# A change to a kernel

A Trainium2 kernel in raw Bass. Each change is traced through the code before it is run; then its result is given, and at the end why.

## The inputs

From the reference program:

~~~python
D_MODEL = 1024
BATCH = 1
SEQ = 1024
DEPTH = 1
MIX_WIDTH = D_MODEL // 2
HG_KEY_DIM = 128
HG_HEADS = MIX_WIDTH // HG_KEY_DIM
HG_VAL_DIM = MIX_WIDTH // HG_HEADS
HG_KEY_WIDTH = HG_HEADS * HG_KEY_DIM
HG_WIDTH = HG_HEADS * HG_VAL_DIM
HG_CHUNK = 64
DIFF_HEAD_DIM = 64
DIFF_HEADS = MIX_WIDTH // (2 * DIFF_HEAD_DIM)
DIFF_QK_WIDTH = DIFF_HEADS * 2 * DIFF_HEAD_DIM
DIFF_V_WIDTH = DIFF_HEADS * 2 * DIFF_HEAD_DIM
Q_BLOCK = 128
IN_WIDTH = 2 * HG_KEY_WIDTH + 2 * HG_WIDTH + 2 * DIFF_QK_WIDTH + 2 * DIFF_V_WIDTH + 2 * D_MODEL
RMS_EPS = 1e-6
kernel_name = "hybrid_hgrn2_diffattn_gated_block"
_drawn_inputs = setup_inputs
def setup_inputs(seed: int = 0) -> dict:
    key = jax.random.key(seed)
    ks = jax.random.split(key, 20)
    f32 = jnp.float32
    n = lambda k, shape, s: jax.random.normal(k, shape, f32) * s
    return {
        "x": n(ks[0], (BATCH, SEQ, D_MODEL), 1.0),
        "c": n(ks[1], (BATCH, D_MODEL), 1.0),
        "w_ada": n(ks[2], (DEPTH, D_MODEL, 3 * D_MODEL), D_MODEL ** -0.5),
        "b_ada": n(ks[3], (DEPTH, 3 * D_MODEL), 0.01),
        "g_pre": 1.0 + n(ks[4], (DEPTH, D_MODEL), 0.02),
        "g_post": 1.0 + n(ks[5], (DEPTH, D_MODEL), 0.02),
        "w_in": n(ks[6], (DEPTH, D_MODEL, IN_WIDTH), D_MODEL ** -0.5),
        "lb_logits": n(ks[7], (DEPTH + 1, HG_KEY_WIDTH), 0.5),
        "hg_norm_gain": 1.0 + n(ks[8], (DEPTH, HG_WIDTH), 0.02),
        "lambda_q1": n(ks[9], (DEPTH, DIFF_HEAD_DIM), 0.1),
        "lambda_k1": n(ks[10], (DEPTH, DIFF_HEAD_DIM), 0.1),
        "lambda_q2": n(ks[11], (DEPTH, DIFF_HEAD_DIM), 0.1),
        "lambda_k2": n(ks[12], (DEPTH, DIFF_HEAD_DIM), 0.1),
        "diff_norm_gain": 1.0 + n(ks[13], (DEPTH, DIFF_V_WIDTH), 0.02),
        "w_branch_a": n(ks[14], (DEPTH, HG_WIDTH, D_MODEL), HG_WIDTH ** -0.5),
        "w_branch_b": n(ks[15], (DEPTH, DIFF_V_WIDTH, D_MODEL), DIFF_V_WIDTH ** -0.5),
        "w_out": n(ks[16], (DEPTH, D_MODEL, D_MODEL), D_MODEL ** -0.5),
    }
def setup_inputs(seed=0):
    import zlib
    import numpy as np
    out = dict(_drawn_inputs(seed))
    spreads = {}
    factors = {'b_ada': 3.826,
     'g_pre': 3.243,
     'g_post': 13.595,
     'hg_norm_gain': 31.342,
     'lambda_q1': 27.691,
     'lambda_k1': 41.558,
     'lambda_k2': 37.352,
     'diff_norm_gain': 38.007,
     'lambda_q2': 8.0}
    for name, (base, spread) in spreads.items():
        noise = np.random.default_rng([zlib.crc32(name.encode()), seed]).standard_normal(out[name].shape)
        drawn = base * np.exp(spread * noise) if base else spread * noise
        out[name] = __import__('jax').numpy.asarray(drawn.astype(out[name].dtype))
    for name, factor in factors.items():
        out[name] = (out[name] * factor).astype(out[name].dtype)
    return out
~~~

## The kernel

This version passes the check below. Parts that the changes do not touch are left out, as marked.

~~~python
from contextlib import ExitStack
import numpy as np
import concourse.bass as bass
from concourse import mybir
ALU = mybir.AluOpType
ACT = mybir.ActivationFunctionType
AX_X = mybir.AxisListType.X
F32 = mybir.dt.float32
F32R = mybir.dt.float32r
I32 = mybir.dt.int32
P = 128
D = 1024
S = 1024
KT = D // P
NT = S // P
HALF = 512
HEADS = 4
MIX = 512
LEVELS = [1, 2, 4, 8, 16, 32, 64]
EPS = 1e-6
LAM_INIT = 0.8 - 0.6 * 1.0
NEG = -1e30
BIG = 2.0 ** 64
DOWN = 2.0 ** -8
UP = 2.0 ** 16
RS = 2.0 ** -12
OVER = P / (RS * 2.0 ** 128)
RS_HALF = 2.0 ** -6
HEAD_KINDS = ["f", "q", "i", "hg", "dq", "dk", "dv", "dg"]
BASE = {"q": 0, "f": 512, "i": 1024, "hg": 1536, "dq": 2048, "dk": 2560, "dv": 3072, "dg": 3584,
        "ma": 4096, "mb": 5120}
SLOTS = 2 * len(HEAD_KINDS)
ROUNDS = HEADS + 2
TILES = ROUNDS * SLOTS // 2
BY_DVE = {"hg", "dq", "dk", "dg"}
def kind_of(j):
    r, k = divmod(j, len(HEAD_KINDS))
    if r < HEADS:
        return HEAD_KINDS[k], BASE[HEAD_KINDS[k]] + P * r
    name = "ma" if r == HEADS else "mb"
    return name, BASE[name] + P * k
def dve_reads(g):
    return sum(kind_of(n // 2)[0] in BY_DVE for n in range(g))
def units(r, s, v):
    out = []
    a = r - 1
    att = 0 <= a < HEADS
    rec = r < HEADS
    if v == 0:
        if att and 2 <= s <= 9:
            out.append(("pv", a, s - 2))
        if att and s <= 7:
            out.append(("qk", a, s))
        if att and 1 <= s <= 8:
            out.append(("tr", a, 2 * (s - 1)))
        if rec:
            out += {8: [("lev", r, 4)], 9: [("lev", r, 6)], 10: [("lev", r, 8)], 11: [("vt", r, 1)], 12: [("kt", r, 1)],
                    13: [("st", r, 1)], 14: [("dvt", r, 0), ("o", r, 1)], 15: [("ssa", r, 1)]}.get(s, [])
        if att and s in (11, 12):
            out.append(("ssb", a, s - 11))
    else:
        if att and 5 <= s <= 8:
            out.append(("tr", a, 2 * (s - 1) + 1))
        if rec:
            out += {4: [("lev", r, 0)], 5: [("lev", r, 1)], 6: [("lev", r, 2)], 7: [("lev", r, 3)],
                    8: [("lev", r, 5)], 9: [("lev", r, 7)], 10: [("vt", r, 0)], 11: [("kt", r, 0)],
                    12: [("st", r, 0)], 13: [("o", r, 0)], 14: [("dvt", r, 1), ("ssa", r, 0)]}.get(s, [])
        if r >= HEADS and (r, s) != (HEADS, 0):
            out.append(("br", 0, SLOTS * (r - HEADS) + s - 1))
    return out
def all_units():
    out = [u for r in range(ROUNDS) for s in range(SLOTS) for v in range(2) for u in units(r, s, v)]
    return out + [("br", 0, 2 * SLOTS - 1)]
ORDER = all_units()
AT = {u: n for n, u in enumerate(ORDER)}
BANK_Y = {"ssa": "act", "pv": "act", "vt": "act", "kt": "act", "o": "act", "lev": "dve", "st": "dve", "br": "dve"}
BANK_X = {"tr": "act", "dvt": "act", "ssb": "act"}
O_SPLITS = {(HEADS - 1, 14): [(0, 0), (0, 2)], (HEADS - 1, 15): [(0, 1)], (HEADS, 0): [(0, 3), (0, 4)],
            (HEADS, 10): [(1, 0)], (HEADS, 11): [(1, 1)], (HEADS, 12): [(1, 2)], (HEADS, 13): [(1, 3)],
            (HEADS, 14): [(1, 4)]}
FINISH_A = [[(1, 3), (1, 4)]] * (HEADS - 1) + [[(0, 15), (1, 0)]]
FINISH_B = [(1, 13), (1, 14)]
ROOT_A = [[(1, 3), (1, 3)]] * (HEADS - 1) + [[(0, 15), (1, 0)]]
def at_end(r, s, plan):
    return [(h, n) for h in range(HEADS) for n in range(2)
            for dr, ds in [(plan[h] if isinstance(plan[0], list) else plan)[n]] if (h + dr, ds) == (r, s)]
def before(u, names):
    return sum(x[0] in names for x in ORDER[:AT[u]])
def y_act(u):
    return before(u, [k for k, e in BANK_Y.items() if e == "act"])
def y_dve(u):
    return before(u, [k for k, e in BANK_Y.items() if e == "dve"])
def x_act(u):
    return before(u, list(BANK_X))
def build(nc, x, c, w_ada, b_ada, g_pre, g_post, w_in, lb_logits, hg_norm_gain, lambda_q1, lambda_k1,
          lambda_q2, lambda_k2, diff_norm_gain, w_branch_a, w_branch_b, w_out, out):
    ctx = ExitStack()
    with ctx:
        BLOCK = 4096
        START = 16512
        def block_at(name, at, n=1, dt=F32, shape=None):
            return nc.alloc_sbuf_tensor_at(name, shape or [P, n * 1024], dt, offset=START + int(at * BLOCK))
# ... lines 103 to 116 left out
        st = block_at("st", 35)
# ... lines 118 to 120 left out
        Y_AT = [34, 36, 37, 39, 40, 41, 42, 43]
# ... lines 122 to 141 left out
        WO_AT = [38, 48, 49, 26, 27, 28, 29, 47]
# ... lines 143 to 146 left out
        def small(name, n, dt=F32):
            t = nc.alloc_sbuf_tensor_at(name, [P, n], dt, offset=small_at[0])
            small_at[0] += 4 * ((n + 7) // 8 * 8)
            return t
# ... lines 151 to 155 left out
        def col(n):
            used[0] += n
            return cols[:, used[0] - n:used[0]]
# ... lines 159 to 161 left out
        VECS = used[0]
# ... lines 163 to 168 left out
        f64_, f128_ = col(16), col(8)
        lam_sum, lam_exp, neg_lam = col(2), col(2), col(1)
        mx, nm, den, rden, c1 = col(2), col(4), col(4), col(2), col(1)
        ss_o, r_o, t_o = col(NT), col(NT), col(1)
# ... lines 173 to 176 left out
        lam_in = block_at("lam_in", 47, 1, F32, [P, 4, 64])
# ... lines 178 to 183 left out
        sig = f2
        pj = [ctx.enter_context(nc.psum_tensor(f"pj{n}", [P, HALF], F32)) for n in range(2)]
        sp = ctx.enter_context(nc.psum_tensor("sp", [P, 2, 1024], F32))
        bx = ctx.enter_context(nc.psum_tensor("bx", [P, HALF], F32))
        by = ctx.enter_context(nc.psum_tensor("by", [P, HALF], F32))
        def sem(name):
            return ctx.enter_context(nc.semaphore(name))
# ... lines 191 to 193 left out
        s_lam = sem("s_lam")
# ... lines 195 to 214 left out
        s_lamd = sem("s_lamd")
# ... lines 216 to 220 left out
        s_pa = sem("s_pa")
        s_pd = sem("s_pd")
        s_unit = {n: sem("s_u_" + n) for n in ("ssa", "pv", "tr", "ssb", "vt", "lev", "kt", "dvt", "st", "o", "br", "qk")}
        s_ya = sem("s_ya")
        s_yd = sem("s_yd")
# ... lines 226 to 236 left out
        s_oah = sem("s_oah")
# ... lines 238 to 263 left out
        s_ysum = sem("s_ysum")
# ... lines 265 to 270 left out
        def tr_count(tiles):
            h, i = divmod(tiles, NT)
            return 12 * h + i + max(0, i - 4)
        def rms_a(h):
            return stage if h < HEADS - 1 else k
        def h_part(n):
            half, kk = divmod(n, KT)
            return kk, slice(kk * S + half * HALF, kk * S + (half + 1) * HALF)
        def h_low(eng, n):
            _, ks = h_part(n)
            eng.wait_ge(s_htmp, n + 1)
            eng.wait_ge(s_hhi, n + 1)
            eng.tensor_tensor(h_lo[:, ks], h_tmp[n % 4][:, :], h_hi[:, ks].bitcast(F32), ALU.subtract).then_inc(s_h[n % 2], 1)
        @block.sync
        def _(sp_):
            def load_w(j):
                _, base = kind_of(j)
                if j >= 2:
                    sp_.wait_ge(s_wlo, j - 1)
                sp_.dma_start(w_raw[j % 2][:, :].rearrange("p (k n) -> p k n", k=KT),
                              w_in_v[:, :, base:base + P]).then_inc(s_w[j % 2], 16)
            def load_wb(m):
                b, mm = divmod(m, KT)
                if m:
                    sp_.wait_ge(s_wblo, m)
                else:
                    sp_.wait_ge(s_yd, y_dve(("st", HEADS - 1, 0)))
                src = (w_branch_a if b == 0 else w_branch_b)[0].rearrange("(k p) n -> p k n", p=P)
                sp_.dma_start(wb_raw[:, :].rearrange("p (k n) -> p k n", k=HEADS),
                              src[:, :, mm * P:(mm + 1) * P]).then_inc(s_wb, 16)
            for t in range(NT):
                sp_.dma_start(x_in[:, t * D:(t + 1) * D], x_v[t * P:(t + 1) * P, :]).then_inc(s_xl[t], 16)
                if t == 1:
                    row = 0
                    for v in (c, b_ada, g_pre, g_post, hg_norm_gain, diff_norm_gain, lb_logits):
                        rows = v.rearrange("a (k p) -> (a k) p", p=P)
                        sp_.dma_start(vec_rows[row:row + rows.shape[0], :], rows).then_inc(s_small, 16)
                        row += rows.shape[0]
            for kt_ in range(KT):
                if kt_ in (2, 3):
                    load_w(kt_ - 2)
                sp_.dma_start(ada[:, kt_ * 2 * D:(kt_ + 1) * 2 * D],
                              w_ada[0, kt_ * P:(kt_ + 1) * P, 0:2 * D]).then_inc(s_ada[kt_], 16)
            for j in range(TILES):
                if j >= 2:
                    load_w(j)
                if 2 <= j <= 4:
                    if j == 2:
                        for n in range(2):
                            sp_.wait_ge(s_h[n], KT)
                    for kt_ in range(3 * (j - 2), min(3 * (j - 1), KT)):
                        sp_.dma_start(ada_g[:, kt_ * D:(kt_ + 1) * D],
                                      w_ada[0, kt_ * P:(kt_ + 1) * P, 2 * D:3 * D]).then_inc(s_agl, 16)
                r, kk = divmod(j, 8)
                if j >= HEADS * 8:
# ... lines 326 to 348 left out
        def _(pool):
            def select(t, view, pattern, base, mult, fill, op=ALU.is_ge):
                pool.affine_select(out=view, in_=view, compare_op=op, fill=fill, base=base,
                                   pattern=pattern, channel_multiplier=mult).then_inc(s_const, 1)
                done[0] += 1
            done = [0]
            for t, v in [(ident, 0.0), (causal, 0.0), (ones, 1.0)] + [(m, 1.0) for m in masks]:
                pool.memset(t[:, :], v).then_inc(s_const, 1)
                done[0] += 1
            pool.wait_ge(s_const, done[0])
            select(ident, ident[:, :], [[-1, P]], 0, 1, 1.0, ALU.not_equal)
            select(causal, causal[:, :], [[-1, P]], 0, 1, NEG)
            for g, m in zip(LEVELS, masks):
                view = m[:, :].rearrange("p (b j) -> p b j", j=g)
                select(m, view, [[-2 * g, 64 // g], [0, g]], 0, 1, 0.0)
            pool.wait_ge(s_const, done[0])
            for g, m in zip(LEVELS, masks):
                view = m[:, :].rearrange("p (b j) -> p b j", j=g)
                select(m, view, [[2 * g, 64 // g], [0, g]], g - 1, -1, 0.0)
            for j in range(TILES):
                if j == 2:
                    for n in range(1, 2 * KT, 2):
                        h_low(pool, n)
                pool.wait_ge(s_w[j % 2], 16 * (j // 2 + 1))
                if j >= 2:
                    pool.wait_ge(s_proj, 2 * (j - 1))
                pool.tensor_copy(w_hi[j % 2][:, :], w_raw[j % 2][:, :]).then_inc(s_whi, 1)
                pool.wait_ge(s_whi, j + 1)
                pool.tensor_tensor(w_lo[j % 2][:, :], w_raw[j % 2][:, :], w_hi[j % 2][:, :].bitcast(F32),
                                   ALU.subtract).then_inc(s_wlo, 1)
        N_IDENT = 10 + 1
        N_CONST = 10 + 2 + 7 + 7
        @block.tensor
        def _(pe):
            def unit_start(u):
                if u[0] in BANK_X:
                    if x_act(u):
                        pe.wait_ge(s_xa, x_act(u))
                elif u[0] in BANK_Y:
                    if y_act(u):
                        pe.wait_ge(s_ya, y_act(u))
                    if y_dve(u):
                        pe.wait_ge(s_yd, y_dve(u))
            def unit(u):
# ... lines 393 to 463 left out
                elif name == "br":
# ... lines 465 to 468 left out
                    for h4 in range(HEADS):
# ... lines 470 to 473 left out
                        last = pe.matmul(by[:, :], wl, o_hi[b][:, os_], start=False, stop=(h4 == HEADS - 1))
                last.then_inc(s_unit[name], 1)
            pe.wait_ge(s_const, N_IDENT)
            pe.wait_ge(s_small, 7 * 16)
            pe.transpose(bx[:, 0:VECS], vec_rows[0:VECS, :], ident[0:VECS, 0:VECS]).then_inc(s_vect, 1)
            pe.wait_ge(s_const, N_CONST)
            for n in range(2 * KT):
                kk, half = n % KT, n // KT
                pe.wait_ge(s_xn, 4 * (half + 1))
                if n >= 4:
                    pe.wait_ge(s_xt, n - 3)
                if n == KT:
                    pe.wait_ge(s_acc, KT - 1)
                bank = sp[:, (n % 4) // 2, (n % 2) * HALF:(n % 2 + 1) * HALF]
                for t in range(4):
                    last = pe.transpose(bank[:, t * P:(t + 1) * P],
                                        x_in[:, (4 * half + t) * D + kk * P:(4 * half + t) * D + (kk + 1) * P], ident[:, :])
                last.then_inc(s_xtr, 1)
# ... lines 492 to 526 left out
                    last = pe.matmul(pj[g % 2][:, :], wl, h_hi[:, hs], start=False, stop=(kk == KT - 1))
                last.then_inc(s_proj, 1)
            unit(("br", 0, 2 * SLOTS - 1))
            for n in range(KT):
                bank = (bx, by)[n // 4]
                if n == 4:
                    pe.wait_ge(s_ysum, 2 * SLOTS)
                last = pe.matmul(bank[:, (n % 4) * P:(n % 4 + 1) * P], gate_col[:, n:n + 1].to_broadcast([P, P]),
                                 ident[:, :], start=True, stop=True)
            last.then_inc(s_gb, 1)
            for t in range(NT):
                if t >= 2:
                    pe.wait_ge(s_y2f, t - 1)
# ... lines 540 to 547 left out
                                             rhs[:, kk * D + n * HALF:kk * D + (n + 1) * HALF],
                                             start=(kk == 0 and lhs is yh and rhs is wo_hi),
                                             stop=(kk == KT - 1 and lhs is yl))
                last.then_inc(s_y2, 1)
        @block.scalar
        def _(act):
            for n, t in enumerate((lambda_q1, lambda_k1, lambda_q2, lambda_k2)):
                act.dma_start(lam_in[:, n, :], t.to_broadcast([P, 64])).then_inc(s_lam, 16)
            act.wait_ge(s_vec, 1)
            act.activation(c_sig, c_col, ACT.Sigmoid).then_inc(s_sigc, 1)
            act.wait_ge(s_lb, 1)
            act.activation(lb, lb_diff, ACT.Sigmoid).then_inc(s_sigc, 1)
            act.activation(one_less_lb, lb_diff, ACT.Sigmoid, scale=-1.0).then_inc(s_sigc, 1)
            for t in range(NT):
                act.wait_ge(s_xl[t], 16)
                if t:
                    act.wait_ge(s_ssx, t)
                act.activation(sq_x[:, :], x_in[:, t * D:(t + 1) * D], ACT.Square,
                               accum_out=ss_x[:, t:t + 1]).then_inc(s_ssx, 1)
            act.wait_ge(s_rx, 1)
            act.activation(r_x, r_x, ACT.Sqrt).then_inc(s_rsq, 1)
            act.wait_ge(s_rx, 2)
            for t in range(NT):
                act.activation(x_in[:, t * D:(t + 1) * D], x_in[:, t * D:(t + 1) * D], ACT.Copy,
                               scale=r_x[:, t:t + 1]).then_inc(s_xn, 1)
            for n in range(2 * KT):
                kk, half = n % KT, n // KT
                act.wait_ge(s_xtr, n + 1)
                act.activation(x_t[:, kk * S + half * HALF:kk * S + (half + 1) * HALF],
                               sp[:, (n % 4) // 2, (n % 2) * HALF:(n % 2 + 1) * HALF], ACT.Copy).then_inc(s_xt, 1)
            act.wait_ge(s_lamd, 1)
            act.activation(lam_exp, lam_sum, ACT.Exp).then_inc(s_lame, 1)
            act.wait_ge(s_mod, 1)
            act.wait_ge(s_xt, 2 * KT)
# ... lines 582 to 585 left out
            def evict(g):
                name, _ = kind_of(g // 2)
                r, s = divmod(g, SLOTS)
                src = pj[g % 2]
                ts = slice((g % 2) * HALF, (g % 2 + 1) * HALF)
                act.wait_ge(s_proj, g + 1)
                if name == "f":
                    if r:
                        act.wait_ge(s_unit["ssa"], 2 * r)
                    act.activation(f[:, ts], src[:, :], ACT.Sigmoid)
                    act.activation(k[:, ts], src[:, :], ACT.Sigmoid, scale=-1.0).then_inc(s_pa, 1)
                elif name == "q":
                    if r:
                        act.wait_ge(s_unit["o"], 2 * r)
                    act.activation(q[:, ts], src[:, :], ACT.Copy).then_inc(s_pa, 1)
                elif name == "i":
                    if r:
                        act.wait_ge(s_oah, 2 * r)
                    act.activation(stage[:, ts], src[:, :], ACT.Copy).then_inc(s_pa, 1)
                elif name == "dv":
                    act.wait_ge(s_unit["vt"], 2 * (r + 1))
                    act.activation(stage[:, ts], src[:, :], ACT.Copy).then_inc(s_pa, 1)
                elif name in ("hg", "dg"):
                    if r:
                        act.wait_ge(s_oah if name == "hg" else s_obh, 2 * r)
                    act.activation((gate_a if name == "hg" else gate_b)[:, ts], src[:, :], ACT.Sigmoid).then_inc(s_pa, 1)
                elif name == "dq":
                    if r:
                        act.wait_ge(s_unit["qk"], 16 * r)
                    else:
                        act.wait_ge(s_agd, KT)
                    for m in range(2):
                        last = act.activation(q_st[m][0:64, ts], src[64 * m:64 * m + 64, :], ACT.Copy)
                    last.then_inc(s_pa, 1)
                elif name == "dk":
                    for m in range(2):
                        act.activation(k_hh[m][0:64, ts], src[64 * m:64 * m + 64, :], ACT.Copy)
                        last = act.activation(k_hh[m][64:P, ts], src[64 * m:64 * m + 64, :], ACT.Copy)
                    last.then_inc(s_pa, 1)
                else:
                    n = g - SLOTS * HEADS
                    if n:
                        act.wait_ge(s_ysum, n)
                    else:
                        act.wait_ge(s_upd, 8 * HEADS)
                    act.activation(sig[:, :], src[:, :], ACT.Sigmoid).then_inc(s_pa, 1)
            def unit(u):
                name, h, n = u
                if name == "qk":
                    i, w = n, (n + 1) * P
                    for m in range(2):
                        no = NT * h + i
                        act.wait_ge(s_max, 2 * no + m + 1)
                        if m == 0 and no >= 2:
                            act.wait_ge(s_unit["tr"], tr_count(no - 1))
                        if m == 1 and i > 0:
                            act.wait_ge(s_comb, no)
                        if m == 1 and i == 0 and h > 0:
                            act.wait_ge(s_obh, 2 * h)
                        dst = p0[i % 2] if m == 0 else p1
                        act.activation(dst[:, 0:w], sp[:, m, 0:w], ACT.Exp, bias=nm[:, 2 * (i % 2) + m:2 * (i % 2) + m + 1],
                                       scale=0.125, accum_out=den[:, 2 * (i % 2) + m:2 * (i % 2) + m + 1]).then_inc(s_exp, 1)
                elif name == "tr":
                    i, half = divmod(n, 2)
                    w = min(4, i + 1 - 4 * half) * P
                    act.wait_ge(s_unit["tr"], before(u, ["tr"]) + 1)
                    if half == 0 and NT * h + i > 0:
                        act.wait_ge(s_unit["pv"], NT * h + i)
                    act.activation(at[:, half * HALF:half * HALF + w], bx[:, 0:w], ACT.Copy).then_inc(s_xa, 1)
                elif name == "pv":
                    act.wait_ge(s_unit["pv"], NT * h + n + 1)
                    act.activation(ob[:, h * S + n * P:h * S + (n + 1) * P], by[:, 0:P], ACT.Copy).then_inc(s_ya, 1)
                elif name == "vt":
                    act.wait_ge(s_unit["vt"], 2 * h + n + 1)
                    act.activation(v_tok[:, n * HALF:(n + 1) * HALF], by[:, :], ACT.Copy).then_inc(s_ya, 1)
                elif name == "dvt":
                    act.wait_ge(s_unit["dvt"], 2 * h + n + 1)
                    act.activation(va_tok[:, n * HALF:(n + 1) * HALF], bx[:, :], ACT.Copy).then_inc(s_xa, 1)
                elif name == "kt":
                    act.wait_ge(s_unit["kt"], 2 * h + n + 1)
                    act.activation(kt[:, n * HALF:(n + 1) * HALF], by[:, :], ACT.Copy).then_inc(s_ya, 1)
                elif name == "o":
                    act.wait_ge(s_unit["o"], 2 * h + n + 1)
                    act.activation(oa[:, h * S + n * HALF:h * S + (n + 1) * HALF], by[:, :], ACT.Copy).then_inc(s_ya, 1)
                    act.wait_ge(s_clipa, 2 * h + n + 1)
                    zs = slice(n * HALF, (n + 1) * HALF)
                    act.activation(k[:, zs], k[:, zs], ACT.Square, scale=DOWN).then_inc(s_sqa, 1)
                elif name == "ssa":
                    act.wait_ge(s_unit["ssa"], 2 * h + n + 1)
                    if h < HEADS - 1 and n == 0:
                        act.wait_ge(s_unit["dvt"], 2 * (h + 1))
                    act.activation(rms_a(h)[:, n * HALF:(n + 1) * HALF], by[:, :], ACT.Copy).then_inc(s_ya, 1)
                elif name == "ssb":
                    act.wait_ge(s_unit["ssb"], 2 * h + n + 1)
                    act.activation(p1[:, n * HALF:(n + 1) * HALF], bx[:, :], ACT.Copy).then_inc(s_xa, 1)
                elif name == "br" and n >= SLOTS and n % 2 == 1:
                    m = (n - SLOTS) // 2
                    act.wait_ge(s_ysum, n + 1)
                    act.activation(y_hi[m][:, :], y[m][:, :], ACT.Copy).then_inc(s_yhi, 1)
            def root(rv, rt, buf, h, n):
                act.wait_ge(rv, 2 * h + n + 1)
                zs = slice(n * HALF, (n + 1) * HALF)
                act.activation(buf[:, zs], buf[:, zs], ACT.Sqrt).then_inc(rt, 1)
            def wb_high(m):
                act.wait_ge(s_wb, 16 * (m + 1))
                if m:
                    act.wait_ge(s_unit["br"], 2 * m)
                act.activation(wb_hi[:, :], wb_raw[:, :], ACT.Copy).then_inc(s_wbhi, 1)
            def o_high(b, n):
                done = (s_oah, s_obh)[b]
                cut = slice(n * S, (n + 1) * S) if n < 3 else slice(3 * S + (n - 3) * HALF, 3 * S + (n - 2) * HALF)
                act.wait_ge(done, 2 * (n + 1) if n < 3 else 4 + n)
                if b == 0 and n in (0, 2):
                    act.wait_ge(s_unit["o"], 2 * HEADS)
                act.activation(o_hi[b][:, cut], (oa, ob)[b][:, cut], ACT.Copy).then_inc(s_ohi[b], 1)
            for g in range(ROUNDS * SLOTS):
                r, s = divmod(g, SLOTS)
                late = s in (1, 2)
                if g and not late:
                    evict(g - 1)
                if r >= HEADS and s % 2 == 1:
                    wb_high(KT * (r - HEADS) + s // 2)
                for u in sorted(units(r, s, 0), key=lambda u: u[0] == "qk"):
                    unit(u)
                if late:
                    evict(g - 1)
                for u in units(r, s, 1):
                    unit(u)
                for h, n in at_end(r, s, ROOT_A):
                    root(s_rva, s_rta, rms_a(h), h, n)
                for h, n in at_end(r, s, FINISH_B):
                    root(s_rvb, s_rtb, p1, h, n)
                for b, n in O_SPLITS.get((r, s), []):
                    o_high(b, n)
                if 1 <= r <= HEADS and s == 9:
# ... lines 721 to 740 left out
        def _(dve):
            seq = [0]
            def then(ins):
                seq[0] += 1
                ins.then_inc(s_dv, 1)
                dve.wait_ge(s_dv, seq[0])
            dve.wait_ge(s_vect, 1)
            dve.tensor_copy(vec_cols, bx[:, 0:VECS]).then_inc(s_vec, 1)
            dve.wait_ge(s_vec, 1)
            dve.tensor_tensor(lb_diff, lb_raw[:, 0:HEADS], lb_raw[:, HEADS:2 * HEADS], ALU.subtract).then_inc(s_lb, 1)
            dve.wait_ge(s_sigc, 1)
            then(dve.tensor_tensor(c_silu, c_col, c_sig, ALU.mult))
            dve.tensor_scalar(gain_a, gain_a, RS_HALF, None, ALU.mult)
            dve.tensor_scalar(gain_b, gain_b, (1.0 - LAM_INIT) * RS_HALF, None, ALU.mult).then_inc(s_gain, 1)
            dve.wait_ge(s_lam, 64)
            then(dve.tensor_tensor(lam_in[:, 0, :], lam_in[:, 0, :], lam_in[:, 1, :], ALU.mult))
            then(dve.tensor_tensor(lam_in[:, 2, :], lam_in[:, 2, :], lam_in[:, 3, :], ALU.mult))
            dve.reduce_sum(lam_sum[:, 0:1], lam_in[:, 0, :], AX_X)
            dve.reduce_sum(lam_sum[:, 1:2], lam_in[:, 2, :], AX_X).then_inc(s_lamd, 1)
            dve.wait_ge(s_ssx, NT)
            then(dve.tensor_scalar(ss_x, ss_x, RS / D, EPS * RS, ALU.mult, ALU.add))
            dve.reciprocal(r_x, ss_x).then_inc(s_rx, 1)
            dve.wait_ge(s_rsq, 1)
            dve.tensor_scalar(r_x, r_x, RS_HALF, None, ALU.mult).then_inc(s_rx, 1)
            for kk in range(KT):
# ... lines 766 to 769 left out
                    if kk == 0:
                        dve.tensor_scalar(acc[:, zs], row, c_silu[:, 0:1], None, ALU.mult).then_inc(s_acc, 1)
                    else:
                        dve.wait_ge(s_acc, kk)
                        dve.scalar_tensor_tensor(out=acc[:, zs], in0=row, scalar=c_silu[:, kk:kk + 1], in1=acc[:, zs],
                                                 op0=ALU.mult, op1=ALU.add).then_inc(s_acc, 1)
            dve.wait_ge(s_modp, 1)
            then(dve.tensor_tensor(mod_both, bx[:, 0:2 * KT], b_mod, ALU.add))
            dve.scalar_tensor_tensor(out=mod_s, in0=mod_1, scalar=1.0, in1=pre_col, op0=ALU.add,
                                     op1=ALU.mult).then_inc(s_mod, 1)
            dve.wait_ge(s_mod, 1)
            dve.wait_ge(s_xt, 2 * KT)
            for n in range(2 * KT):
# ... lines 783 to 795 left out
            def evict(g):
                name, _ = kind_of(g // 2)
                r, s = divmod(g, SLOTS)
                src = pj[g % 2]
                ts = slice((g % 2) * HALF, (g % 2 + 1) * HALF)
                if name == "f":
                    dve.wait_ge(s_pa, g + 1)
                    dve.tensor_scalar(f[:, ts], f[:, ts], one_less_lb[:, r:r + 1], lb[:, r:r + 1], ALU.mult, ALU.add)
                    dve.tensor_scalar(k[:, ts], k[:, ts], one_less_lb[:, r:r + 1], None, ALU.mult).then_inc(s_f, 1)
                elif name in ("hg", "dg"):
                    dve.wait_ge(s_pa, g + 1)
                    gate = gate_a if name == "hg" else gate_b
                    dve.tensor_tensor(gate[:, ts], gate[:, ts], src[:, :], ALU.mult).then_inc(s_pd, 1)
                elif name == "dq":
                    dve.wait_ge(s_pa, g + 1)
                    for m in range(2):
                        last = dve.tensor_tensor(q_st[m][64:P, ts], src[64 * m:64 * m + 64, :],
                                                 q_st[m][0:64, ts].bitcast(F32), ALU.subtract)
                    last.then_inc(s_pd, 1)
                elif name == "dk":
                    dve.wait_ge(s_pa, g + 1)
                    for m in range(2):
                        for half in range(2):
                            hp = slice(64 * half, 64 * half + 64)
                            last = dve.tensor_tensor(k_ll[m][hp, ts], src[64 * m:64 * m + 64, :],
                                                     k_hh[m][0:64, ts].bitcast(F32), ALU.subtract)
                    last.then_inc(s_pd, 1)
            fs = {1: f[:, :], 2: f2[:, :], 4: f[:, 0:256], 8: f[:, 256:384], 16: f[:, 384:448], 32: f[:, 448:480],
                  64: f64_, 128: f128_}
            def update(h, g):
                pairs = fs[g].rearrange("p (b s) -> p b s", s=2)
                qv = q[:, :].rearrange("p (b s j) -> p b s j", s=2, j=g)[:, :, 1, :]
                kv = k[:, :].rearrange("p (b s j) -> p b s j", s=2, j=g)[:, :, 0, :]
                shape = [P, 512 // g, g]
                dve.tensor_tensor(qv, qv, pairs[:, :, 0:1].to_broadcast(shape), ALU.mult)
                dve.tensor_tensor(kv, kv, pairs[:, :, 1:2].to_broadcast(shape), ALU.mult).then_inc(s_upd, 1)
            def products(g):
                pairs = fs[g].rearrange("p (b s) -> p b s", s=2)
                then(dve.tensor_tensor(fs[2 * g], pairs[:, :, 0], pairs[:, :, 1], ALU.mult))
            def unit(u):
# ... lines 836 to 845 left out
                elif name == "lev":
# ... lines 847 to 857 left out
                    else:
                        g = LEVELS[n - 2]
                        dve.wait_ge(s_upd, 8 * h + n - 1)
                        update(h, g)
                        dve.wait_ge(s_yd, y_dve(u))
                        dst = sc[:, :].rearrange("p (c b s j) -> p c b s j", c=NT, s=2, j=g)[:, :, :, 1, :]
                        mask = masks[n - 2][:, :].bitcast(I32).rearrange("p (a b j) -> p a b j", a=1, j=g)
                        src = by[:, :].rearrange("p (c b j) -> p c b j", c=NT, j=g)
                        dve.copy_predicated(dst, mask.to_broadcast([P, NT, 64 // g, g]), src).then_inc(s_yd, 1)
                        products(g)
                elif name == "st":
                    dve.wait_ge(s_unit["st"], 2 * h + n + 1)
                    if n == 0:
                        dve.wait_ge(s_upd, 8 * h + 8)
                    for cc in range(4 * n, min(4 * n + 4, NT - 1)):
                        dst, src = st[:, cc * P:(cc + 1) * P], by[:, (cc % 4) * P:(cc % 4 + 1) * P]
                        if cc == 0:
                            ins = dve.tensor_copy(dst, src)
                        else:
                            ins = dve.scalar_tensor_tensor(out=dst, in0=st[:, (cc - 1) * P:cc * P], scalar=f128_[:, cc:cc + 1],
                                                           in1=src, op0=ALU.mult, op1=ALU.add)
                        then(ins)
                    dve.tensor_copy(t_o, f128_[:, 0:1]).then_inc(s_yd, 1)
                elif name == "o":
                    dve.wait_ge(s_ya, y_act(u) + 1)
                    zs = slice(n * HALF, (n + 1) * HALF)
                    dve.tensor_scalar(k[:, zs], oa[:, h * S + n * HALF:h * S + (n + 1) * HALF], BIG, -BIG,
                                      ALU.min, ALU.max).then_inc(s_clipa, 1)
                elif name in ("ssa", "ssb"):
                    buf = rms_a(h) if name == "ssa" else p1
# ... lines 888 to 894 left out
                    dve.scalar_tensor_tensor(out=buf[:, zs], in0=buf[:, zs], scalar=OVER, in1=buf[:, zs], op0=ALU.is_gt,
                                             op1=ALU.mult).then_inc(s_rva if name == "ssa" else s_rvb, 1)
                elif name == "br":
                    m, half = divmod(n % SLOTS, 2)
                    dve.wait_ge(s_unit["br"], n + 1)
                    dve.wait_ge(s_pa, SLOTS * HEADS + n + 1)
                    ys = y[m][:, half * HALF:(half + 1) * HALF]
                    if n < SLOTS:
                        dve.tensor_tensor(ys, by[:, :], sig[:, :], ALU.mult).then_inc(s_yd, 1)
                        dve.wait_ge(s_yd, y_dve(u) + 1)
                        dve.tensor_copy(t_o, sig[:, 0:1]).then_inc(s_ysum, 1)
                    else:
                        dve.tensor_tensor(sig[:, :], by[:, :], sig[:, :], ALU.mult).then_inc(s_yd, 1)
                        dve.wait_ge(s_yd, y_dve(u) + 1)
                        dve.tensor_tensor(ys, ys, sig[:, :], ALU.add).then_inc(s_ysum, 1)
            def y_low(m):
                dve.wait_ge(s_yhi, m + 1)
                dve.tensor_tensor(y_lo[m][:, :], y[m][:, :], y_hi[m][:, :].bitcast(F32),
                                  ALU.subtract).then_inc(s_ylo, 1)
            def wb_low(m):
                dve.wait_ge(s_wbhi, m + 1)
                dve.tensor_tensor(wb_lo[:, :], wb_raw[:, :], wb_hi[:, :].bitcast(F32), ALU.subtract).then_inc(s_wblo, 1)
            def o_low(b, n):
                cut = slice(n * S, (n + 1) * S) if n < 3 else slice(3 * S + (n - 3) * HALF, 3 * S + (n - 2) * HALF)
                dve.wait_ge(s_ohi[b], n + 1)
                dve.tensor_tensor(o_lo[b][:, cut], (oa, ob)[b][:, cut], o_hi[b][:, cut].bitcast(F32),
                                  ALU.subtract).then_inc(s_olo[b], 1)
            def combine(h, i):
                w, pair = (i + 1) * P, 2 * (i % 2)
                dve.wait_ge(s_exp, 2 * (NT * h + i) + 2)
                then(dve.reciprocal(rden[:, 0:2], den[:, pair:pair + 2]))
                then(dve.tensor_tensor(c1, rden[:, 1:2], neg_lam, ALU.mult))
                then(dve.tensor_scalar(p1[:, 0:w], p1[:, 0:w], c1, None, ALU.mult))
                dve.scalar_tensor_tensor(out=p0[i % 2][:, 0:w], in0=p0[i % 2][:, 0:w], scalar=rden[:, 0:1], in1=p1[:, 0:w],
                                         op0=ALU.mult, op1=ALU.add).then_inc(s_comb, 1)
            def finish(rt, o, gain, gate, h, n, done):
                dve.wait_ge(rt, 2 * h + n + 1)
                buf = rms_a(h) if o is oa else p1
                zs = slice(n * HALF, (n + 1) * HALF)
                os_ = o[:, h * S + n * HALF:h * S + (n + 1) * HALF]
                then(dve.tensor_tensor(os_, os_, buf[:, zs], ALU.mult))
                dve.scalar_tensor_tensor(out=os_, in0=os_, scalar=gain[:, h:h + 1], in1=gate[:, zs],
                                         op0=ALU.mult, op1=ALU.mult).then_inc(done, 1)
            for g in range(ROUNDS * SLOTS):
                r, s = divmod(g, SLOTS)
                a = r - 1
                late = s in (1, 2)
                if g and not late:
                    evict(g - 1)
                if r >= HEADS and s % 2 == 1:
                    wb_low(KT * (r - HEADS) + s // 2)
                for u in units(r, s, 0):
                    if u[0] != "ssb":
                        unit(u)
                if late:
                    evict(g - 1)
                if r == 0 and 5 <= s <= 8:
                    if s == 5:
                        dve.wait_ge(s_agl, 16 * KT)
# ... lines 954 to 962 left out
                    dve.wait_ge(s_gps, 1)
                    then(dve.tensor_tensor(gate_col, bx[:, 0:KT], b_gate, ALU.add))
                    dve.tensor_tensor(gate_col, gate_col, post_col, ALU.mult).then_inc(s_gp, 1)
                if r == HEADS + 1 and s >= 3 and s % 2 == 1:
                    y_low((s - 3) // 2)
                for u in units(r, s, 1):
                    unit(u)
                if 1 <= r <= HEADS and s <= 7:
                    combine(a, s)
                if 1 <= r <= HEADS and s in (12, 13):
                    unit(("ssb", a, s - 12))
                for h, n in at_end(r, s, FINISH_A):
                    finish(s_rta, oa, gain_a, gate_a, h, n, s_oah)
                for h, n in at_end(r, s, FINISH_B):
                    finish(s_rtb, ob, gain_b, gate_b, h, n, s_obh)
                for b, n in O_SPLITS.get((r, s), []):
                    o_low(b, n)
                if 1 <= r <= HEADS and s == 9:
                    dve.wait_ge(s_ya, y_act(("pv", a, 7)) + 1)
                    for z in range(2):
                        dve.tensor_scalar(p1[:, z * HALF:(z + 1) * HALF], ob[:, a * S + z * HALF:a * S + (z + 1) * HALF],
                                          BIG, -BIG, ALU.min, ALU.max).then_inc(s_clipb, 1)
            unit(("br", 0, 2 * SLOTS - 1))
            y_low(KT - 1)
# ... lines 987 to 1005 left out
_INS = ["x", "c", "w_ada", "b_ada", "g_pre", "g_post", "w_in", "lb_logits", "hg_norm_gain", "lambda_q1", "lambda_k1",
        "lambda_q2", "lambda_k2", "diff_norm_gain", "w_branch_a", "w_branch_b", "w_out"]
def kernel(**inputs):
# ... lines 1009 to 1012 left out
    for name in _INS:
        a = np.ascontiguousarray(inputs[name])
        arrays[f"in_{name}"] = a
        args.append(nc.dram_tensor(f"in_{name}", a.shape, mybir.dt.from_np(a.dtype), kind="ExternalInput").ap())
    out = nc.dram_tensor("out_x", inputs["x"].shape, F32, kind="ExternalOutput").ap()
# ... lines 1018 to 1021 left out
~~~

## The check

Each version is built for the chip and then run in the instruction-level simulator with its race detector on. The run must end, and the outputs must be finite and agree with the reference within bounds. A version can fail by a data race, a semaphore race, a deadlock, NaN or inf, wrong values, a read of memory that it has not written, or a refusal by the build. The simulator fills memory that was never written with NaN and refuses most reads of bytes that still belong to an earlier tile. The race detector takes semaphore waits and drains, with what follows from them, as order. Queue order serves between TensorE's matmuls and transposes, except in the row-tile case below; on another engine it does not order a compute instruction's write after an earlier compute instruction's read, whatever the distance. It also counts as data races, when nothing orders them, two engines on one PSUM bank and 32-partition quadrant, reads included; two matmuls from different row tiles of one tiling mode into one bank and quadrant; and two Pool instructions in which different Q7 cores both read or both write the same 16 partitions, the cores being counted from each operand's start partition. A wait on an engine's compute instruction covers its earlier compute instructions. Most reads of SBUF or PSUM bytes last written under another tensor's name are refused, padding included.

## Change 1, to the kernel above

~~~diff
--- before.py
+++ after.py
@@ -41,6 +41,13 @@
     return name, BASE[name] + P * k
 def dve_reads(g):
     return sum(kind_of(n // 2)[0] in BY_DVE for n in range(g))
+def br_slot(n):
+    first = SLOTS * HEADS
+    if n < 10:
+        return first + n + 3
+    if n < SLOTS:
+        return first + {10: 13, 11: 13, 12: 14, 13: 15, 14: 16, 15: 16}[n]
+    return first + n + 1
 def units(r, s, v):
     out = []
     a = r - 1
@@ -65,8 +72,7 @@
             out += {4: [("lev", r, 0)], 5: [("lev", r, 1)], 6: [("lev", r, 2)], 7: [("lev", r, 3)],
                     8: [("lev", r, 5)], 9: [("lev", r, 7)], 10: [("vt", r, 0)], 11: [("kt", r, 0)],
                     12: [("st", r, 0)], 13: [("o", r, 0)], 14: [("dvt", r, 1), ("ssa", r, 0)]}.get(s, [])
-        if r >= HEADS and (r, s) != (HEADS, 0):
-            out.append(("br", 0, SLOTS * (r - HEADS) + s - 1))
+        out += [("br", 0, n) for n in range(2 * SLOTS) if br_slot(n) == SLOTS * r + s]
     return out
 def all_units():
     out = [u for r in range(ROUNDS) for s in range(SLOTS) for v in range(2) for u in units(r, s, v)]
@@ -75,12 +81,14 @@
 AT = {u: n for n, u in enumerate(ORDER)}
 BANK_Y = {"ssa": "act", "pv": "act", "vt": "act", "kt": "act", "o": "act", "lev": "dve", "st": "dve", "br": "dve"}
 BANK_X = {"tr": "act", "dvt": "act", "ssb": "act"}
-O_SPLITS = {(HEADS - 1, 14): [(0, 0), (0, 2)], (HEADS - 1, 15): [(0, 1)], (HEADS, 0): [(0, 3), (0, 4)],
+O_SPLITS = {(HEADS - 1, 15): [(0, 0)], (HEADS, 0): [(0, 1)], (HEADS, 1): [(0, 2), (0, 3)], (HEADS, 2): [(0, 4)],
             (HEADS, 10): [(1, 0)], (HEADS, 11): [(1, 1)], (HEADS, 12): [(1, 2)], (HEADS, 13): [(1, 3)],
             (HEADS, 14): [(1, 4)]}
-FINISH_A = [[(1, 3), (1, 4)]] * (HEADS - 1) + [[(0, 15), (1, 0)]]
-FINISH_B = [(1, 13), (1, 14)]
-ROOT_A = [[(1, 3), (1, 3)]] * (HEADS - 1) + [[(0, 15), (1, 0)]]
+FINISH_A = [[(1, 3), (1, 4)]] * (HEADS - 1) + [[(1, 0), (1, 1)]]
+FINISH_B = [(1, 14), (1, 14)]
+ROOT_A = [[(1, 3), (1, 3)]] * (HEADS - 1) + [[(1, 0), (1, 1)]]
+def wb_at(g):
+    return [m for m in range(2 * KT) if br_slot(2 * m) == g + 1]
 def at_end(r, s, plan):
     return [(h, n) for h in range(HEADS) for n in range(2)
             for dr, ds in [(plan[h] if isinstance(plan[0], list) else plan)[n]] if (h + dr, ds) == (r, s)]
@@ -307,12 +315,12 @@
                         sp_.dma_start(vec_rows[row:row + rows.shape[0], :], rows).then_inc(s_small, 16)
                         row += rows.shape[0]
             for kt_ in range(KT):
-                if kt_ in (2, 3):
-                    load_w(kt_ - 2)
+                if kt_ == 3:
+                    load_w(0)
                 sp_.dma_start(ada[:, kt_ * 2 * D:(kt_ + 1) * 2 * D],
                               w_ada[0, kt_ * P:(kt_ + 1) * P, 0:2 * D]).then_inc(s_ada[kt_], 16)
             for j in range(TILES):
-                if j >= 2:
+                if j >= 1:
                     load_w(j)
                 if 2 <= j <= 4:
                     if j == 2:
@@ -482,7 +490,7 @@
                 pe.wait_ge(s_xn, 4 * (half + 1))
                 if n >= 4:
                     pe.wait_ge(s_xt, n - 3)
-                if n == KT:
+                if n == 12:
                     pe.wait_ge(s_acc, KT - 1)
                 bank = sp[:, (n % 4) // 2, (n % 2) * HALF:(n % 2 + 1) * HALF]
                 for t in range(4):
@@ -530,7 +538,7 @@
             for n in range(KT):
                 bank = (bx, by)[n // 4]
                 if n == 4:
-                    pe.wait_ge(s_ysum, 2 * SLOTS)
+                    pe.wait_ge(s_ysum, SLOTS)
                 last = pe.matmul(bank[:, (n % 4) * P:(n % 4 + 1) * P], gate_col[:, n:n + 1].to_broadcast([P, P]),
                                  ident[:, :], start=True, stop=True)
             last.then_inc(s_gb, 1)
@@ -551,8 +559,6 @@
                 last.then_inc(s_y2, 1)
         @block.scalar
         def _(act):
-            for n, t in enumerate((lambda_q1, lambda_k1, lambda_q2, lambda_k2)):
-                act.dma_start(lam_in[:, n, :], t.to_broadcast([P, 64])).then_inc(s_lam, 16)
             act.wait_ge(s_vec, 1)
             act.activation(c_sig, c_col, ACT.Sigmoid).then_inc(s_sigc, 1)
             act.wait_ge(s_lb, 1)
@@ -567,6 +573,8 @@
             act.wait_ge(s_rx, 1)
             act.activation(r_x, r_x, ACT.Sqrt).then_inc(s_rsq, 1)
             act.wait_ge(s_rx, 2)
+            for n, t in enumerate((lambda_q1, lambda_k1, lambda_q2, lambda_k2)):
+                act.dma_start(lam_in[:, n, :], t.to_broadcast([P, 64])).then_inc(s_lam, 16)
             for t in range(NT):
                 act.activation(x_in[:, t * D:(t + 1) * D], x_in[:, t * D:(t + 1) * D], ACT.Copy,
                                scale=r_x[:, t:t + 1]).then_inc(s_xn, 1)
@@ -624,11 +632,19 @@
                     last.then_inc(s_pa, 1)
                 else:
                     n = g - SLOTS * HEADS
-                    if n:
-                        act.wait_ge(s_ysum, n)
-                    else:
+                    m, half = divmod(n % SLOTS, 2)
+                    if n == 0:
+                        act.wait_ge(s_unit["o"], 2 * HEADS)
+                    elif n == 2:
+                        act.wait_ge(s_oah, 2 * HEADS)
+                    elif n == 6:
+                        act.wait_ge(s_unit["qk"], 16 * HEADS)
+                    elif n == SLOTS:
                         act.wait_ge(s_upd, 8 * HEADS)
-                    act.activation(sig[:, :], src[:, :], ACT.Sigmoid).then_inc(s_pa, 1)
+                    elif n > SLOTS:
+                        act.wait_ge(s_ysum, n - SLOTS)
+                    dst = sig if n >= SLOTS else y[m][:, half * HALF:(half + 1) * HALF]
+                    act.activation(dst[:, :], src[:, :], ACT.Sigmoid).then_inc(s_pa, 1)
             def unit(u):
                 name, h, n = u
                 if name == "qk":
@@ -680,7 +696,7 @@
                     act.activation(p1[:, n * HALF:(n + 1) * HALF], bx[:, :], ACT.Copy).then_inc(s_xa, 1)
                 elif name == "br" and n >= SLOTS and n % 2 == 1:
                     m = (n - SLOTS) // 2
-                    act.wait_ge(s_ysum, n + 1)
+                    act.wait_ge(s_ysum, n - SLOTS + 1)
                     act.activation(y_hi[m][:, :], y[m][:, :], ACT.Copy).then_inc(s_yhi, 1)
             def root(rv, rt, buf, h, n):
                 act.wait_ge(rv, 2 * h + n + 1)
@@ -703,14 +719,14 @@
                 late = s in (1, 2)
                 if g and not late:
                     evict(g - 1)
-                if r >= HEADS and s % 2 == 1:
-                    wb_high(KT * (r - HEADS) + s // 2)
                 for u in sorted(units(r, s, 0), key=lambda u: u[0] == "qk"):
                     unit(u)
                 if late:
                     evict(g - 1)
                 for u in units(r, s, 1):
                     unit(u)
+                for m in wb_at(g):
+                    wb_high(m)
                 for h, n in at_end(r, s, ROOT_A):
                     root(s_rva, s_rta, rms_a(h), h, n)
                 for h, n in at_end(r, s, FINISH_B):
@@ -752,11 +768,6 @@
             then(dve.tensor_tensor(c_silu, c_col, c_sig, ALU.mult))
             dve.tensor_scalar(gain_a, gain_a, RS_HALF, None, ALU.mult)
             dve.tensor_scalar(gain_b, gain_b, (1.0 - LAM_INIT) * RS_HALF, None, ALU.mult).then_inc(s_gain, 1)
-            dve.wait_ge(s_lam, 64)
-            then(dve.tensor_tensor(lam_in[:, 0, :], lam_in[:, 0, :], lam_in[:, 1, :], ALU.mult))
-            then(dve.tensor_tensor(lam_in[:, 2, :], lam_in[:, 2, :], lam_in[:, 3, :], ALU.mult))
-            dve.reduce_sum(lam_sum[:, 0:1], lam_in[:, 0, :], AX_X)
-            dve.reduce_sum(lam_sum[:, 1:2], lam_in[:, 2, :], AX_X).then_inc(s_lamd, 1)
             dve.wait_ge(s_ssx, NT)
             then(dve.tensor_scalar(ss_x, ss_x, RS / D, EPS * RS, ALU.mult, ALU.add))
             dve.reciprocal(r_x, ss_x).then_inc(s_rx, 1)
@@ -773,6 +784,11 @@
                         dve.wait_ge(s_acc, kk)
                         dve.scalar_tensor_tensor(out=acc[:, zs], in0=row, scalar=c_silu[:, kk:kk + 1], in1=acc[:, zs],
                                                  op0=ALU.mult, op1=ALU.add).then_inc(s_acc, 1)
+            dve.wait_ge(s_lam, 64)
+            then(dve.tensor_tensor(lam_in[:, 0, :], lam_in[:, 0, :], lam_in[:, 1, :], ALU.mult))
+            then(dve.tensor_tensor(lam_in[:, 2, :], lam_in[:, 2, :], lam_in[:, 3, :], ALU.mult))
+            dve.reduce_sum(lam_sum[:, 0:1], lam_in[:, 0, :], AX_X)
+            dve.reduce_sum(lam_sum[:, 1:2], lam_in[:, 2, :], AX_X).then_inc(s_lamd, 1)
             dve.wait_ge(s_modp, 1)
             then(dve.tensor_tensor(mod_both, bx[:, 0:2 * KT], b_mod, ALU.add))
             dve.scalar_tensor_tensor(out=mod_s, in0=mod_1, scalar=1.0, in1=pre_col, op0=ALU.add,
@@ -869,6 +885,8 @@
                     dve.wait_ge(s_unit["st"], 2 * h + n + 1)
                     if n == 0:
                         dve.wait_ge(s_upd, 8 * h + 8)
+                    else:
+                        dve.wait_ge(s_yd, y_dve(("st", h, 0)) + 1)
                     for cc in range(4 * n, min(4 * n + 4, NT - 1)):
                         dst, src = st[:, cc * P:(cc + 1) * P], by[:, (cc % 4) * P:(cc % 4 + 1) * P]
                         if cc == 0:
@@ -876,8 +894,10 @@
                         else:
                             ins = dve.scalar_tensor_tensor(out=dst, in0=st[:, (cc - 1) * P:cc * P], scalar=f128_[:, cc:cc + 1],
                                                            in1=src, op0=ALU.mult, op1=ALU.add)
-                        then(ins)
-                    dve.tensor_copy(t_o, f128_[:, 0:1]).then_inc(s_yd, 1)
+                        if cc == min(4 * n + 3, NT - 2):
+                            ins.then_inc(s_yd, 1)
+                        else:
+                            then(ins)
                 elif name == "o":
                     dve.wait_ge(s_ya, y_act(u) + 1)
                     zs = slice(n * HALF, (n + 1) * HALF)
@@ -900,9 +920,7 @@
                     dve.wait_ge(s_pa, SLOTS * HEADS + n + 1)
                     ys = y[m][:, half * HALF:(half + 1) * HALF]
                     if n < SLOTS:
-                        dve.tensor_tensor(ys, by[:, :], sig[:, :], ALU.mult).then_inc(s_yd, 1)
-                        dve.wait_ge(s_yd, y_dve(u) + 1)
-                        dve.tensor_copy(t_o, sig[:, 0:1]).then_inc(s_ysum, 1)
+                        dve.tensor_tensor(ys, by[:, :], ys, ALU.mult).then_inc(s_yd, 1)
                     else:
                         dve.tensor_tensor(sig[:, :], by[:, :], sig[:, :], ALU.mult).then_inc(s_yd, 1)
                         dve.wait_ge(s_yd, y_dve(u) + 1)
@@ -941,10 +959,8 @@
                 late = s in (1, 2)
                 if g and not late:
                     evict(g - 1)
-                if r >= HEADS and s % 2 == 1:
-                    wb_low(KT * (r - HEADS) + s // 2)
                 for u in units(r, s, 0):
-                    if u[0] != "ssb":
+                    if u[0] not in ("ssa", "ssb"):
                         unit(u)
                 if late:
                     evict(g - 1)
@@ -966,11 +982,18 @@
                 if r == HEADS + 1 and s >= 3 and s % 2 == 1:
                     y_low((s - 3) // 2)
                 for u in units(r, s, 1):
-                    unit(u)
+                    if u[0] != "ssa":
+                        unit(u)
+                for m in wb_at(g):
+                    wb_low(m)
                 if 1 <= r <= HEADS and s <= 7:
                     combine(a, s)
-                if 1 <= r <= HEADS and s in (12, 13):
-                    unit(("ssb", a, s - 12))
+                if 1 <= r <= HEADS and s in (13, 14):
+                    unit(("ssb", a, s - 13))
+                if r < HEADS and s == 15:
+                    unit(("ssa", r, 0))
+                if 1 <= r <= HEADS and s == 0:
+                    unit(("ssa", a, 1))
                 for h, n in at_end(r, s, FINISH_A):
                     finish(s_rta, oa, gain_a, gate_a, h, n, s_oah)
                 for h, n in at_end(r, s, FINISH_B):
~~~

### Trace

Step 1. Hunks in order.
- `br_slot` and `units`: branch units move to slots 67-76, 77, 77, 78, 79, 80, 80, then 81-95; order of users of bank `by`.
- `O_SPLITS`, `FINISH_A`, `FINISH_B`, `ROOT_A`, `wb_at`: slots of root, finish and high/low splits; semaphores s_oah, s_obh, s_rta, s_rtb, s_ohi.
- SP: `load_w(0)` at kt_ 3, `load_w(1)` in the tile loop.
- PE: the s_acc wait moves from n == 8 to n == 12; the s_ysum wait before `by` becomes 16.
- ACT: lam_in DMAs come after s_rx 2; evict of ma writes y[m] instead of sig; y_hi's s_ysum wait changes; wb_high goes after the units.
- DVE: the lambda block moves after acc; `st` drops its t_o copy and its last write increments s_yd; br n < 16 multiplies y in place; wb_low, ssa and ssb are placed later.

Step 2. Branch order. br_slot(0) = 67, br_slot(9) = 76, br 10 and 11 are at 77, br 12 at 78, br 13 at 79, br 14 and 15 at 80, br_slot(16) = 81 and br_slot(30) = 95. br_slot(31) = 96 lies outside the rounds, and `all_units` appends it once. ORDER has each unit once, so the y_dve counts stay consistent.

Step 3. Does wb conversion still fit? wb_at gives m = 0 at g = 66, m = 5 at 76, m = 6 at 77, m = 15 at 94. `wb_high(6)` waits s_unit["br"] >= 12, and br 10 and 11 are in slot 77. PE's br 11 needs DVE's br 10, which DVE runs before `wb_low` in that slot. ACT needs evict(75) only at slot 76. For SP, the visible wait is `sp_.wait_ge(s_wblo, m)`, satisfied by wb_low(m-1), which sits no later than slot 64 + 2m, while tile 33 + m is first projected in slot 66 + 2m. The call site of load_wb is left out; nothing printed makes a cycle.

Step 4. New evict target. For n = 0 ACT waits s_unit["o"] >= 8 and writes y[0] at block 34; PE issues the last o in slot 62, so it is met. For n = 2 (evict at slot 67) it waits s_oah >= 8; finish A for head 3 runs at (4,0) and (4,1), slots 64 and 65. For n = 6 (slot 71) it waits s_unit["qk"] >= 64; PE's eighth qk of head 3 is in slot 71 and depends on pv, tr and exp of earlier slots. No cycle there. Which old names lie under blocks 34 to 43 is left out, so the aliasing cannot be fully checked.

Step 5. y in place. `dve.tensor_tensor(ys, by[:, :], ys, ALU.mult)` follows `dve.wait_ge(s_pa, SLOTS * HEADS + n + 1)`, so ACT's write precedes it. It has one PSUM input, which the Trainium skill's PSUM page allows. At n >= 16, `dve.wait_ge(s_yd, y_dve(u) + 1)` comes before the add and covers the earlier write of ys.

Step 6. sig and s_ysum. Only n >= 16 increments s_ysum now, 16 in all, matching `pe.wait_ge(s_ysum, SLOTS)`. Evict n = 17 waits 1, set by br 16. y_hi for n = 17 waits 2, set by br 17. Consistent. Evict n = 16 waits s_upd 32, as n = 0 did.

Step 7. `st`. n = 0 handles cc 0 to 3, with the increment on cc 3; n = 1 waits `y_dve(("st", h, 0)) + 1` before cc 4 reads st[3], then cc 6 increments s_yd. The same-engine read after write has its semaphore, which the skill's VectorE page calls for. One increment per unit remains.

Step 8. Front end. `load_w(0)` and `load_w(1)` have no wait and keep their semaphores. DVE's `s_lam` wait comes after the acc loop; ACT issues those DMAs after s_rx 2, which DVE increments before acc. ACT's s_lamd wait comes after its x_t copies and needs nothing ACT does later. PE's s_acc 7 at n = 12 is met by DVE without PE's later transposes. What the wait protects is not printed, nor is what else lies at lam_in's block 47, so neither is judged.

Step 9. Branch A finish. ssa(h,0) on DVE is at slot 15 and ssa(h,1) at slot 0 of the next round. For head 3, ROOT_A has (4,0) and (4,1): ACT's root(3,0) waits s_rva >= 7, set at (3,15), and root(3,1) waits 8, set at (4,0). Finish follows in the same slots. o_high(0,0) at (3,15) waits s_oah 2; (0,1) at (4,0) waits 4; (0,2) and (0,3) at (4,1) wait 6 and 7, the seventh coming at (4,0); (0,4) at (4,2) waits 8, coming at (4,1). All are met.

Step 10. Branch B finish. Do the consumers of s_obh still follow? `FINISH_B = [(1, 14), (1, 14)]`, so at_end gives (h,0) and (h,1) only at (h+1, 14). For head 3 that is (4,14), for ACT's `root(s_rtb...)` and DVE's `finish(...)` alike. Before it s_obh is 6, from heads 0, 1 and 2 at (1,14), (2,14), (3,14).

The context lines of O_SPLITS keep `(HEADS, 13): [(1, 3)]`. At (4,13) ACT calls o_high(1, 3): done is s_obh, and n = 3 gives `act.wait_ge(done, 2 * (n + 1) if n < 3 else 4 + n)`, that is s_obh >= 7.

The seventh increment is DVE's finish(3,0) at (4,14), which first runs `dve.wait_ge(rt, 2 * h + n + 1)` with s_rtb >= 7. ACT's root(3,0) gives that, in ACT's slot (4,14), behind the blocked wait in ACT's own program order. No other printed line increments s_obh or s_rtb.

DVE stalls too: at (4,13) its `o_low(1, 3)` waits s_ohi[1] >= 4, which the blocked o_high would give. PE, Pool and SP then run dry behind them.

Step 11. Could it be escaped? The earlier splits (1,0), (1,1), (1,2) at (4,10) to (4,12) wait 2, 4 and 6 and pass. (1,3) is the only one moved ahead of its producer: the earlier plan finished (3,0) at (4,13), the new one at (4,14). The ssb move to slots 13 and 14 agrees with FINISH_B.

Step 12. Weighing. The cycle is ACT o_high(1,3) at slot 77 → DVE finish(3,0) → ACT root(3,0) at slot 78, and it arises on every schedule. The aliasing under y and lam_in stays a possible, unproven race and ranks below. The forecast is that the run stops with ACT waiting on s_obh and DVE on s_ohi.

Verdict before the run: it deadlocks (chance of passing: 3 in 100).

### Result

The version deadlocked.

~~~text
DeadlockException: Deadlock detected!
simulate(): machine quiescent with 14 timeline(s) still parked — deadlock:
  Core 0: DVE waits for ACT, ACT waits for DVE.
  Core 0: DVE is stuck at I-8316 (TensorTensor, kernel.py:938): s_ohib (Sem182) is 3 and must be >= 4. ACT I-6703 (Activation, kernel.py:716) would add 1, but ACT is stuck at it; 1 more instruction would add to it.
  Core 0: ACT is stuck at I-6703 (Activation, kernel.py:716): s_obh (Sem177) is 6 and must be >= 7. DVE I-8329 (TensorScalarPtr, kernel.py:954) would add 1, but comes 7
~~~

## Trying a fix

Step 10 found this fault: at slot (4,13) I-6703 is `o_high(1, 3)`, parked with s_obh at 6, and I-8316 is `o_low(1, 3)`, parked with s_ohib at 3. The message is cut at "comes 7". Split (1, 3) must follow finish B at (4,14).

~~~diff
--- before.py
+++ after.py
@@ -83,6 +83,6 @@
 BANK_X = {"tr": "act", "dvt": "act", "ssb": "act"}
 O_SPLITS = {(HEADS - 1, 15): [(0, 0)], (HEADS, 0): [(0, 1)], (HEADS, 1): [(0, 2), (0, 3)], (HEADS, 2): [(0, 4)],
-            (HEADS, 10): [(1, 0)], (HEADS, 11): [(1, 1)], (HEADS, 12): [(1, 2)], (HEADS, 13): [(1, 3)],
-            (HEADS, 14): [(1, 4)]}
+            (HEADS, 10): [(1, 0)], (HEADS, 11): [(1, 1)], (HEADS, 12): [(1, 2)],
+            (HEADS, 14): [(1, 3), (1, 4)]}
 FINISH_A = [[(1, 3), (1, 4)]] * (HEADS - 1) + [[(1, 0), (1, 1)]]
 FINISH_B = [(1, 14), (1, 14)]
~~~

At (4,14) ACT issues both roots and DVE both finishes before their splits, so s_obh reaches 7 and 8 without either split. The order (1, 3), (1, 4) keeps the s_ohi[1] counts, and branch B's first unit comes only at slot 81. Moving a split later adds no earlier write. What remains is a race that the deadlock hid: the memory under `y` and `lam_in` is left out, so a missing wait there is possible but less likely than a pass. Chance of passing: 82 in 100.

The patched version passed the check.

The run confirms the cure: the deadlock is gone, and the full check finds no second fault; the patched version was not run on a chip. No wait is added or dropped. It gives up the slot between splits `(1, 3)` and `(1, 4)`, which now share (4,14). Restoring `(1, 13)` as the first entry of `FINISH_B` is another place (not run), but it would take back part of the change.

## Why change 1 failed

The deciding rule is program order: each engine meets its waits in that order, so nothing behind a blocked one is issued. Within one slot the root and finish loops precede the `O_SPLITS` loop. The first kernel was protected by the old first entry `(1, 13)` of `FINISH_B`. A chip would hang too (not run): the Trainium skill's page on debugging hangs lists unsatisfiable semaphore waits as a cause.

The trace in hindsight. The forecast before the first run was right, and by the real cause. Step 10 decided it, and step 11 rightly named `(1, 3)` as the only split that had come ahead of its producer. Step 1's "placed later" holds for `wb_low` as its place within a slot's code, not as its slot: for m = 8 to 15, `wb_at` puts the call one slot earlier than before.

Step 4 on aliasing under `y`, step 3 on the `load_wb` call site, and step 8 on what the `s_acc` wait protects and what shares block 47 all touched left-out lines and stayed open. The printed `WO_AT` does list 47, which step 8 did not mention, but no printed line uses that list. The patched version changes only two entries of `O_SPLITS` and passed, so the check finds no fault at those places; that settles nothing about the chip.

To carry over. When a table moves a producer to a later slot or a consumer to an earlier one, recheck every table that places the other side: in each engine's program order, the wait must not come ahead of the step that leads to its own increment.
